# A change to a kernel

A Trainium2 kernel in raw Bass. Each change is traced through the code before it is run; then its result is given, and at the end why.

## The inputs

From the reference program:

~~~python
D_MODEL = 1024
BATCH = 1
SEQ = 256
DEPTH = 2
RET_HEADS = 4
RET_DK = 256
RET_DV = 512
RET_CHUNK = 128
MLA_HEADS = 8
MLA_NOPE = 128
MLA_ROPE = 64
MLA_V = 128
MLA_Q_RANK = 256
MLA_KV_RANK = 256
ATTN_Q_BLOCK = 128
MOBA_HEADS = 16
MOBA_DH = D_MODEL // MOBA_HEADS
MOBA_BLOCK = 256
MOBA_TOPK = 3
MOBA_Q_CHUNK = 32
ROPE_THETA = 10000.0
LN_EPS = 1e-5
RMS_EPS = 1e-6
NEG = -1e30
DN_ALPHA = (2.0 * DEPTH) ** 0.25
DN_BETA = (8.0 * DEPTH) ** -0.25
N_EVEN = (DEPTH + 1) // 2
N_ODD = DEPTH // 2
RET_W = RET_HEADS * RET_DV
MLA_W = MLA_HEADS * MLA_V
MOBA_W = MOBA_HEADS * MOBA_DH
EVEN_SPLITS = (RET_HEADS * RET_DK, RET_HEADS * RET_DK, RET_W, RET_W,
               MLA_Q_RANK, MLA_KV_RANK, MLA_ROPE, MLA_W)
EVEN_IN = sum(EVEN_SPLITS)
ODD_SPLITS = (MOBA_W, MOBA_W, MOBA_W, MOBA_W)
ODD_IN = sum(ODD_SPLITS)
DEPTH_2 = 1
CHUNK = 64
ATT_HEADS = 8
ATT_HEAD_DIM = 64
ATT_WIDTH = ATT_HEADS * ATT_HEAD_DIM
N_PREV_CHUNKS = 8
BAND_CHUNKS = N_PREV_CHUNKS + 1
SSD_CONV = 4
def setup_inputs(seed=0):
    out = dict(first_inputs(seed))
    for name, value in second_inputs(seed + 1).items():
        if name != "x":
            out[name + "_2"] = value
    return out
def setup_inputs(seed=0):
    import zlib
    import numpy as np
    out = dict(_drawn_inputs(seed))
    spreads = {}
    factors = {'q_norm_even': 8.0, 'kv_norm_even': 8.0, 'rel_bias_2': 8.0, 'conv_b_2': 6.454}
    for name, (base, spread) in spreads.items():
        noise = np.random.default_rng([zlib.crc32(name.encode()), seed]).standard_normal(out[name].shape)
        drawn = base * np.exp(spread * noise) if base else spread * noise
        out[name] = __import__('jax').numpy.asarray(drawn.astype(out[name].dtype))
    for name, factor in factors.items():
        out[name] = (out[name] * factor).astype(out[name].dtype)
    return out
~~~

## The kernel

This version passes the check below. Parts that the changes do not touch are left out, as marked.

~~~python
from contextlib import ExitStack
import numpy as np
import concourse.bass as bass
from concourse import mybir
F32 = mybir.dt.float32
F32R = mybir.dt.float32r
I32 = mybir.dt.int32
ALU = mybir.AluOpType
ACT = mybir.ActivationFunctionType
AX = mybir.AxisListType.X
P = 128
S = 256
D = 1024
T = S // P
KD = D // P
NCOL = 512
NEG = -1e30
LN_EPS = 1e-5
RMS_EPS = 1e-6
DN_ALPHA = 4.0 ** 0.25
RET_HEADS, RET_DK, RET_DV = 4, 256, 512
MLA_HEADS, NOPE, ROPE = 8, 128, 64
MOBA_HEADS, DH = 16, 64
BAND_HEADS = 8
SSD_HEADS, SSD_P, SSD_N, SSD_G = 16, 64, 128, 2
CONV_DIM = 1536
CONV_TILES = CONV_DIM // P
TAPS = 4
REL_CLIP = 256
D_FF = 4096
FF_CHUNKS = D_FF // NCOL
RQ, RK, RV, RG, MQ, MKR, MG = 0, 1024, 2048, 4096, 6144, 6656, 6720
SQ, SK, SV, SZ, SX, SDT = 0, 512, 1024, 1536, 2560, 4096
C_ID, C_TRI, C_ONES, C_MASK = 0, 128, 256, 384
C_QN, C_KVN, C_LNG, C_LNB, C_MIX, C_MLP, C_SSDN = 768, 770, 772, 788, 804, 812, 820
C_CONV = 829
C_DT, C_A, C_SKIP = 889, 905, 921
C_END = 937
E_FRET, E_FROPE, E_SIGN, E_END = 256, 257, 258, 259
RAW_SLOTS = 3
WARM = 9
BUSY_MIX = (5, 1)
LAG = 3
HALF = 1024
SLACK = 128
# ... lines 46 to 51 stand in the diff
    i = np.arange(P)
    table = np.zeros((P, C_QN), np.float32)
    table[:, C_ID:C_ID + P] = np.eye(P)
    table[:, C_TRI:C_TRI + P] = i[:, None] <= i[None, :]
    table[:, C_ONES:C_ONES + P] = 1.0
    causal = np.where(i[None, :] <= i[:, None], 0.0, NEG)
    table[:, C_MASK:C_MASK + P] = causal
    table[:, C_MASK + 2 * P:C_MASK + 3 * P] = causal
    decay = np.zeros((P, RET_HEADS, 3, P), np.float32)
    for h in range(RET_HEADS):
        log_g = np.log(1.0 - 2.0 ** (-5.0 - h))
        rel = i[None, :] - i[:, None]
        diag = np.where(rel >= 0, np.exp(log_g * np.maximum(rel, 0)), 0.0)
        decay[:, h, 0] = diag
        decay[:, h, 1] = np.exp(log_g * (rel + P))
        decay[:, h, 2] = diag
    decay *= RET_DK ** -0.5
    return table, decay.reshape(P, -1)
def angle_table(positions):
    i = np.arange(P)
    table = np.zeros((P, E_END), np.float32)
    table[:, 0:S] = np.broadcast_to(np.asarray(positions, np.int32).reshape(1, S), (P, S)).view(np.float32)
    line = np.linspace(0.0, 1.0, P, dtype=np.float32)
    table[:, E_FRET] = np.float32(1.0) / np.power(np.float32(10000.0), line)
    half = np.arange(0, ROPE, 2, dtype=np.float32) / np.float32(ROPE)
    table[:, E_FROPE] = np.tile(np.float32(1.0) / np.power(np.float32(10000.0), half), P // (ROPE // 2))
    table[:, E_SIGN] = np.where(i % ROPE < ROPE // 2, -1.0, 1.0)
    return table
def columns(inputs):
# ... lines 81 to 111 left out
def plan(w):
# ... lines 113 to 117 left out
    def rows(ap, k0, nk, c0, cols):
        return ap[k0 * P:(k0 + nk) * P, c0:c0 + cols].rearrange("(k p) n -> p k n", p=P)
    def load(c, ap, k0, nk, c0, cols=NCOL, order=None, acts_k0=None, src=None, width=None):
        p = Piece(c, src if src is not None else rows(ap, k0, nk, c0, cols), nk,
                  k0 if acts_k0 is None else acts_k0, width or cols, order, cols)
# ... lines 123 to 126 left out
    def whole(c, ap, c0, order=None):
        for k0 in range(0, KD, 4):
            load(c, ap, k0, 4, c0, order=order)
    def step(*s):
        steps.append(s)
    step("turn_x", 0)
    for n, c0 in enumerate((RQ, RQ + NCOL, RK, RK + NCOL)):
        c = chunk("feat", "x", NCOL, "rotate", rot=n, table=0, dst=4 * n)
        load(c, w["w_in_even"], 0, 4, c0, order="pairs")
        if n == 0:
            step("angles", 0)
        load(c, w["w_in_even"], 4, 4, c0, order="pairs")
# ... lines 139 to 181 left out
    for n in range(2):
        c = chunk("feat", "ranks", NCOL, "copy_feat", dst=("R3", n * 1024))
        load(c, None, 0, 2, 0, src=[uq[:, k, 4 * n:4 * n + 4, 0:NOPE] for k in range(2)], acts_k0=0)
        step("epi", c)
        if n == 1:
            step("rope", c_pe)
        c = chunk("feat", "ranks", NCOL, "copy_feat", dst=("R3", 2048 + n * 1024))
        load(c, None, 0, 2, 0, src=[ukv[:, k, 4 * n:4 * n + 4, 0:NOPE] for k in range(2)], acts_k0=2)
        step("epi", c)
    def mla_values(n):
        c = chunk("tok", "ranks", NCOL, "copy_tok", dst=("R1", 1024, 2048 + n * NCOL))
        load(c, None, 0, 2, 0, src=[ukv[:, k, 4 * n:4 * n + 4, NOPE:] for k in range(2)], acts_k0=2)
        step("epi", c)
    def by_halves(make):
        rest = []
        def one():
            at = len(steps)
            make()
            rest.extend(steps[at + 1:])
            p = steps[at][1]
            del steps[at + 1:]
            p.split = True
            rest.insert(0, ("rest", p))
        def two():
            steps.extend(rest)
        return [one, two]
    def pipeline(first, count, per_unit, between):
        assert max(between) <= count + LAG + 1
        def values_at(m):
# ... lines 211 to 228 stand in the diff
                step("values", first + m)
                step("gate", UNIT[first + m])
                if m == count - 1:
                    step("low", UNIT[first + m])
            for m in range(per_unit - 1, count - 1, per_unit):
                if n == values_at(m) + 1:
                    step("low", UNIT[first + m])
            if n < count:
                step("normalise", first + n)
            for f in between.get(n, ()):
                f()
                if n < count and steps[-1][0] == "epi":
                    after.append(steps.pop())
    ys = [chunk("tok", "cat", NCOL, "residual", n=n) for n in range(2)]
    order = [(k0, n) for k0 in range(0, 24, 4) for n in range(2)]
    out_piece = [lambda k0=k0, n=n: load(ys[n], w["w_out_even"], k0, 4, n * NCOL) for k0, n in order]
    mla_values(0)
    between = {0: [lambda: mla_values(1)]}
    between.update({n: [out_piece[n - 1]] for n in range(1, 9)})
    for n, f in enumerate(by_halves(out_piece[8]) + by_halves(out_piece[9]), 9):
        between[n] = [f]
    pipeline(0, MLA_HEADS, 1, between)
    last_two = []
    for f in out_piece[10:12]:
        f()
        last_two.append(steps.pop()[1])
    def halves_of(make, ap, c0, order=None):
        made = []
        def half(k0):
            if k0 == 0:
                made.append(make())
            load(made[0], ap, k0, 4, c0, order=order)
# ... lines 261 to 263 left out
    def moba_part(part, n):
        c0 = 1024 * part + n * NCOL
        if part < 2:
            return halves_of(lambda: chunk("feat", "x", NCOL, "rotate", rot=part, table=1, dst=8 * part + 4 * n),
                             w["w_in_odd"], c0)
        if part == 2:
            return halves_of(lambda: chunk("tok", "x", NCOL, "copy_tok", dst=("R1", 1024, n * NCOL)), w["w_in_odd"], c0)
        return halves_of(lambda: chunk("feat", "x", NCOL, "silu_feat", dst=("R1", 2048 + n * 1024)), w["w_in_odd"], c0)
# ... lines 272 to 276 left out
    (_, first), (_, second), v_end = steps[at:]
    del steps[at:]
    first.home, second.home = "R3", "R1"
    step("weights", first)
# ... lines 281 to 287 left out
    for s in (("tokens", (last_two[1], 1, 0, 3)), ("turn_rows", (0, 0)), ("tokens", (last_two[1], 1, 3, 4)), ("turn_rows", (0, 1)),
              ("part", (first, 0, 0, 4)), ("part", (second, 0, 0, 3)), ("turn_rows", (1, 0)), ("part", (second, 0, 3, 4)), ("turn_rows", (1, 1)),
              ("part", (first, 1, 0, 4)), ("part", (second, 1, 0, 4)), v_end):
        step(*s)
    for part in (0, 1, 3):
        for half, f in enumerate(moba_part(part, 0)):
# ... lines 294 to 305 left out
    def last_pieces():
# ... lines 307 to 313 left out
        for m in range(2):
            for i, name in enumerate(("sides", "out")):
# ... lines 316 to 330 left out
    between = {n: [f] for n, f in enumerate(whole_ones + half_ones)}
    between[3].insert(0, lambda: rope_of(0, 1))
    between[6].insert(0, lambda: rope_of(1, 1))
    for n, m in ((13, 0), (15, 1)):
        for i, f in enumerate(by_halves(lambda m=m: moba_out(0, m, 4))):
# ... lines 336 to 408 left out
    for n, k0, m in ((0, 4, 0), (2, 4, 1), (4, 8, 0), (6, 8, 1)):
        for i, f in enumerate(by_halves(lambda k0=k0, m=m: second_out(k0, m))):
# ... lines 411 to 414 left out
    pipeline(24, BAND_HEADS, 2, between)
# ... lines 416 to 440 left out
UNIT = {a: a if a < 8 else (8 + (a - 8) // 2 if a < 24 else 16 + (a - 24) // 2) for a in range(32)}
LAST_OF_UNIT = {u: max(a for a in UNIT if UNIT[a] == u) for u in range(20)}
def cat_place(u):
    return ("cat", 16 + u) if u < 8 else ("cat2", u - 8 if u < 16 else u - 16)
def build(nc, w, out):
# ... lines 446 to 452 left out
    turn = 0
    for c in sorted(chunks, key=lambda c: order[c.n]):
        if c in down:
            c.pair, c.turn = 2 + down.index(c), None
        elif c.info.get("aside"):
            c.pair, c.turn = 2, None
        else:
            c.pair, c.turn = turn % 2, turn
            turn += 1
    by_turn = {c.turn: c for c in chunks if c.turn is not None}
# ... lines 463 to 470 left out
    with ExitStack() as ctx:
# ... lines 472 to 493 left out
        turned = sb("turned", [P, TURNED, 3 * P])
# ... lines 495 to 507 left out
        acc = ctx.enter_context(nc.psum_tensor("acc", [P, 4, 2, 512], F32))
        aux = acc[:, 2:4].rearrange("p a b n -> p (a b) n")
        ident = cst[:, C_ID:C_ID + P]
# ... lines 511 to 525 left out
        bias = zb[:, 2048:4096].rearrange("p (h n) -> p h n", h=BAND_HEADS)
# ... lines 527 to 541 left out
        names = ("tables_landed", "decay_landed", "x_landed", "early_landed", "raw_rest0", "raw_rest1", "warm_ready", "x_lo_last", "gb_landed", "bias_landed",
# ... lines 543 to 547 left out
                 "negmax_ready", "exp_ready", "probs_ready", "probs_turned", "turned_copied", "values_ready",
                 "out_read", "cat_hi_ready", "cat_lo_ready", "var_ready", "rstd_ready", "normed_turned",
# ... lines 550 to 556 left out
        def due(name, value):
            return sems[name], value
        block = ctx.enter_context(nc.Block())
        class Own:
            def __init__(self, eng, name):
                self.eng, self.name, self.counts, self.last = eng, name, {}, None
            def __call__(self, ins, name=None):
                name = name or self.name
                self.counts[name] = self.counts.get(name, 0) + 1
                self.last = (name, self.counts[name])
                ins.then_inc(sems[name], 1)
            def wait(self):
                self.eng.wait_ge(sems[self.last[0]], self.last[1])
        def backwards(h, n):
            return bass.AP(zb, 2048 + h * S + n - 1, [[4096, P], [-1, n]])
        for p in pieces:
            if p.home is None:
# ... lines 574 to 582 left out
        def place(p, e, low):
            if p.home in (0, 1):
                return p.off + e + (p.off + e) // HALF * SLACK + p.shift[low]
            return p.off + e
        def weights_of(p):
            def tiles(low, b):
                return [b[:, place(p, k * p.cols, low):place(p, k * p.cols, low) + p.cols] for k in range(p.nk)]
            return [tiles(low, b) for low, b in enumerate(room_of(p))]
        def split_views(p, k0, k1):
            r = raw[:, p.slot, k0 * p.raw // p.nk:k1 * p.raw // p.nk]
            ats = [place(p, k0 * p.cols, low) for low in range(2)]
# ... lines 594 to 621 left out
        count = 0
        for p in pieces:
            count += p.full and pool_share(p) in (0, 1, REST)
            n_first[p.n] = count
# ... lines 626 to 637 left out
        def room_free(eng, p):
            if p is by_rows[0]:
                eng.wait_ge(*due("scores_ready", MLA_HEADS))
            if p is by_rows[1]:
                eng.wait_ge(*due("values_ready", MLA_HEADS))
                eng.wait_ge(*due("out_read", MLA_HEADS))
        def hi_first(eng, own, n):
            p = pieces[n]
            eng.wait_ge(raw_landed[p.slot], 16 * p.loads)
            if p.full:
                slot_free(eng, n, True)
                for r, hi, _ in split_views(p, 0, p.nk // 2):
                    ins = eng.activation(hi, r, ACT.Copy)
                own(ins, "hi_half")
        def hi_rest(eng, own, n):
# ... lines 653 to 656 left out
            for r, hi, _ in split_views(p, p.nk // 2 if p.full else 0, p.nk):
                ins = eng.activation(hi, r, ACT.Copy)
# ... lines 659 to 684 left out
        for at, p in enumerate(loading):
# ... lines 686 to 703 left out
        waiting = {at for at, (s0, s1) in enumerate(zip(steps, steps[1:])) if s0[0] in ("piece", "rest") and s1[0] in ("scores", "ssd_cb")}
# ... lines 705 to 723 left out
        def rot_dst(c, n):
            if c.info["dst"] is not None:
# ... lines 726 to 729 left out
        by = lambda e, f=None: [c.read_count for c in chunks if c.epilogue == e and (f is None or f(c))]
# ... lines 731 to 735 left out
        def epi_dst(c):
            i = c.info["dst"]
            if c.layout == "tok":
                r, width, c0 = i
                if r == "R1" and width == 2048:
                    return R1[:, :].rearrange("p (t n) -> p t n", t=T)[:, :, c0:c0 + NCOL]
                if width == 2048:
                    return region[r][:, :].rearrange("p (t n) -> p t n", t=T)[:, :, c0:c0 + NCOL]
                base = (c0 // 2048) * 2048 if width == 1024 else 2048
                v = region[r][:, base:base + T * width].rearrange("p (t n) -> p t n", t=T)
                return v[:, :, c0 - base:c0 - base + c.width]
            r, c0 = i
            return region[r][:, c0:c0 + 1024].rearrange("p (b n) -> p b n", b=2)
        @block.sync
        def _(sp):
# ... lines 751 to 754 left out
            def swap(c):
                pr, m = rot_products(rot_n[c.n]), 1 if c.width == P else 4
                sp.wait_ge(*due("acc_read_act", c.read_count))
                for q in range(4):
                    sp.dma_start(pr[32 * (q ^ 1):32 * (q ^ 1) + 32, 1, 0:m, :], pr[32 * q:32 * q + 32, 0, 0:m, :]).then_inc(rot_swapped[rot_n[c.n] % 2], 16)
            for p in loading:
# ... lines 761 to 781 left out
                for i, src in enumerate(p.srcs):
# ... lines 783 to 800 left out
        def _(pe):
# ... lines 802 to 833 left out
            def keep_busy(bank, count):
                for _ in range(count):
                    ins = pe.matmul(bank[:, 0:S], ident, cst[:, 0:S], start=True, stop=True)
                own(ins)
            def product(p, part=None):
# ... lines 839 to 842 left out
                if p is c.pieces[0]:
# ... lines 844 to 847 left out
                    if c.turn is not None and c.turn >= 2:
                        before = by_turn[c.turn - 2]
# ... lines 850 to 871 left out
            def products_of(p, ks):
# ... lines 873 to 884 left out
                first, last = p is c.pieces[0], p is c.pieces[-1]
# ... lines 886 to 891 left out
                for k in ks:
                    start, stop = first and k == 0, last and k == p.nk - 1
# ... lines 894 to 899 left out
                    if c.layout == "tok":
                        for t in range(T):
# ... lines 902 to 905 left out
                            ins = pe.matmul(o, xl, wh[k], start=False, stop=stop or (t == 1 and k == p.nk - 1 and p is down[1].pieces[-2]))
# ... lines 907 to 921 left out
            def products_of_tokens(p, t, k0=0, k1=4):
# ... lines 923 to 926 left out
                for k in range(k0, k1):
# ... lines 928 to 930 left out
                    start, stop = p is c.pieces[0] and k == 0, p is c.pieces[-1] and k == p.nk - 1
# ... lines 932 to 954 left out
            def rows_of(p, t, k0, k1):
                c = p.chunk
                hi, lo = acts[c.acts]
                if p is c.pieces[0] and t == 0:
                    before = by_turn[c.turn - 2]
# ... lines 960 to 965 left out
                if p.order == "beside":
                    for h in range(2):
                        for x in (hi, lo):
                            for j in range(4):
                                k = 4 * h + j
                                ins = pe.matmul(acc[32 * j:32 * j + 32, c.pair, 0, ts], w_hi[:, p.home, place(p, 0, 0) + 32 * k:place(p, 0, 0) + 32 * k + 32].bitcast(F32), x[:, k, ts].bitcast(F32),
                                                start=(h == 0 and x is hi), stop=(h > 0 and x is lo), skip_group_check=True)
                else:
                    wh, wl = weights_of(p)
                    o = acc[:, c.pair, t, 0:p.cols]
                    for k in range(k0, k1):
# ... lines 977 to 979 left out
                        start, stop = p is c.pieces[0] and k == 0, p is c.pieces[-1] and k == p.nk - 1
# ... lines 981 to 985 left out
                elif k1 == p.nk and p is c.pieces[-1] and c.acts == "cat2":
                    own(ins, "mix_used")
            def mix_turn(t):
# ... lines 989 to 992 left out
                for h in range(2):
                    pe.wait_ge(*due("mix_scaled", 2 * t + h + 1))
                    for k in range(4 * h, 4 * h + 4):
                        ins = pe.transpose(aux[:, k // 2, (k % 2) * P:(k % 2 + 1) * P], rows[:, k * P:(k + 1) * P], ident)
                        if k % 2:
                            own(ins, "mix_turned")
                pe.wait_ge(*due("acc_read_dve", by_turn[v_piece.chunk.turn - 2].read_count))
                if t:
                    state["x"] += 1
            def part(p, t, k0, k1):
                c = p.chunk
                if t == 0 and p is c.pieces[0]:
                    before = by_turn[c.turn - 2]
# ... lines 1006 to 1010 left out
            def turn_rows(t, h):
                pe.wait_ge(*due("rows_done" if h else "rows_half", t + 1))
                for k in range(4 * h, 4 * h + 4):
                    ins = pe.transpose(aux[:, 2 * t + h, (k % 4) * P:(k % 4 + 1) * P], res[:, t, k * P:(k + 1) * P], ident)
# ... lines 1015 to 1026 left out
            def turn_tokens(src, per_bank_signal, tiles=range(KD)):
                for f in tiles:
                    for t in range(T):
                        ins = pe.transpose(aux[:, f // 2, (f % 2) * S + t * P:(f % 2) * S + (t + 1) * P],
                                           src[:, t, f * P:(f + 1) * P], ident)
# ... lines 1032 to 1050 left out
            for s in steps:
# ... lines 1052 to 1070 left out
                elif kind == "ret_scores":
# ... lines 1072 to 1081 left out
                    for j, (o0, i0, n) in enumerate(((0, 0, S), (S, P, P))):
                        for t in range(2):
                            ins = pe.matmul(aux[:, 0, o0:o0 + n], k[:, 2 * h + t, j * P:(j + 1) * P],
                                            q[:, 2 * h + t, i0:i0 + n], start=(t == 0), stop=(t == 1))
                    own(ins, "ret_scored")
                elif kind == "ret_values":
# ... lines 1088 to 1092 left out
                    pr = probs[:, h % 2, :]
                    vs = slice(h * RET_DV, (h + 1) * RET_DV)
                    pe.matmul(aux[:, 2, :], pr[:, 0:P], v_ret[:, 0, vs], start=True, stop=True)
                    pe.matmul(aux[:, 3, :], pr[:, P:2 * P], v_ret[:, 0, vs], start=True, stop=False)
                    pe.matmul(aux[:, 3, :], pr[:, 2 * P:3 * P], v_ret[:, 1, vs], start=False, stop=True).then_inc(sems["ret_summed"], 1)
                elif kind == "ret_turn":
                    h = i
                    gate = R2[:, :].rearrange("p (t n) -> p t n", t=T)
# ... lines 1101 to 1103 left out
                    for half in range(2):
# ... lines 1105 to 1109 left out
                        for f in range(2):
                            for t in range(T):
                                c0 = h * RET_DV + (2 * half + f) * P
                                ins = pe.transpose(aux[:, 1 - half, f * S + t * P:f * S + (t + 1) * P], gate[:, t, c0:c0 + P], ident)
                        own(ins, "ret_turned")
                elif kind == "scores":
# ... lines 1116 to 1129 left out
                        pe.wait_ge(*due("acc_read_act", MOBA_COPIES + 1 + 3 + 2))
                        pe.wait_ge(*due("normed_lo", 4))
                    if a:
                        pe.wait_ge(*due("negmax_ready", a))
                    blocks = ((0, 0, P), (P, P, S))
                    if a < 8:
                        for h in (a, a + 1):
                            qn = R3[:, h * S:(h + 1) * S]
                            kn = R3[:, 2048 + h * S:2048 + (h + 1) * S]
                            for o0, q0, n in blocks:
                                pe.matmul(aux[:, 3 * (h % 2), o0:o0 + n], qn[:, q0:q0 + P], kn[:, 0:n],
                                          start=(o0 == 0), stop=False, skip_group_check=True)
                    for o0, q0, n in blocks:
                        for h in (a, a + 1):
                            r = 64 * (h % 2)
                            o = aux[:, 3 * (h % 2), o0:o0 + n]
                            if a < 8:
                                ins = pe.matmul(o, q_pe[r:r + 64, a // 2, q0:q0 + P], k_pe[r:r + 64, 0, 0:n],
                                                start=False, stop=(o0 > 0), tile_position=(r, 0), skip_group_check=True)
                            elif a < 24:
                                qk = R3[:, :].rearrange("p (q g s) -> p q g s", q=2, g=8)
                                ins = pe.matmul(o, qk[r:r + 64, 0, (a - 8) // 2, q0:q0 + P], qk[r:r + 64, 1, (a - 8) // 2, 0:n],
                                                start=True, stop=True, tile_position=(r, 0))
                            else:
                                qk = R3[:, 0:2048].rearrange("p (q g s) -> p q g s", q=2, g=4)
                                ins = pe.matmul(o, qk[r:r + 64, 0, (a - 24) // 2, q0:q0 + P], qk[r:r + 64, 1, (a - 24) // 2, 0:n],
                                                start=True, stop=True, tile_position=(r, 0))
                            if o0:
                                own(ins, "scores_ready")
# ... lines 1159 to 1169 stand in the diff
                    pe.wait_ge(*due("turned_copied", a + 1))
                    if a:
                        pe.wait_ge(*due("out_read", a))
                    else:
                        pe.wait_ge(*due("acc_read_act", MLA_COPIES))
                    tp = turned[:, a % TURNED, :]
                    v, vs = R1[:, 2048:4096].rearrange("p (t n) -> p t n", t=T), slice(a * P, (a + 1) * P)
                    o = aux[:, 2, (a % 2) * S:(a % 2 + 1) * S]
                    pe.matmul(o, v[:, 0, vs], tp[:, 0:S], start=True, stop=False, skip_group_check=True)
                    pe.matmul(o[:, P:S], v[:, 1, vs], tp[:, S:3 * P], start=False, stop=True,
                              skip_group_check=True).then_inc(sems["values_ready"], 1)
                elif kind == "values" and i % 2:
                    a = i - 1
                    u = UNIT[a]
                    pe.wait_ge(*due("turned_copied", a + 2))
                    pe.wait_ge(*due("out_read", u))
                    if a % 8 == 0:
                        pe.wait_ge(*due("acc_read_act", MLA_COPIES + 3 * (a // 8) if a < 24 else MOBA_COPIES + 1 + 3 + 2 + 1))
                    if a < 24:
                        v, h0 = R1[:, 0:2048].rearrange("p (t n) -> p t n", t=T), a - 8
                    else:
# ... lines 1191 to 1197 stand in the diff
                                ins.then_inc(sems["values_ready"], 1)
                elif kind == "rank_sums":
                    pe.wait_ge(*due("squares_ready", 1))
                    pe.wait_ge(*due("ret_centred", RET_HEADS))
                    sq = R3[:, 0:1024].rearrange("p (k s) -> p k s", k=4)
                    for r in range(2):
                        for t in range(T):
                            for k in range(2):
                                ins = pe.matmul(aux[:, 2, 2 * r + t:2 * r + t + 1], sq[:, 2 * r + k, t * P:(t + 1) * P],
                                                ones[:, 0:1], start=(k == 0), stop=(k == 1))
                    own(ins, "squares_summed")
                elif kind == "rank_spread":
                    pe.wait_ge(*due("diag_ready", 1))
                    own(pe.matmul(aux[:, 3, :], ones, R3[:, 1024:1536], start=True, stop=True), "ranks_spread")
                elif kind == "dt_sum":
                    pe.wait_ge(*due("dt_copied", 1))
                    for t in range(T):
                        ins = pe.matmul(acc[:, i.pair, 1, t * SSD_HEADS:(t + 1) * SSD_HEADS], gated[:, 0, t * P:(t + 1) * P], dt_sel[:, :], start=True, stop=True)
                    own(ins, "dt_summed")
                elif kind == "ssd_cums":
                    pe.wait_ge(*due("a_ready", 1))
                    pe.wait_ge(*due("silu_ready", 2))
                    a = ssd_c[:, 2, :]
                    pe.matmul(aux[0:32, 3, P:2 * P], a, tri, start=True, stop=True)
                    pe.matmul(aux[:, 3, 0:32], tri, a, start=True, stop=True)
                    own(pe.matmul(aux[:, 3, 32:64], ones, a, start=True, stop=True), "cums_ready")
                elif kind == "ssd_cb":
                    pe.wait_ge(*due("silu_ready", 3))
                    pe.wait_ge(*due("cum_turned", 1))
                    pe.wait_ge(*due("edge_ready", 1))
                    for b, (s0, l0) in enumerate(((0, 0), (P, P), (0, P))):
# ... lines 1229 to 1233 left out
                elif kind == "ssd_xs":
                    pe.wait_ge(*due("edge_ready", 1) if i == 0 else due("cb_read", 1))
                    for f in range(8):
                        ins = pe.transpose(aux[:, 2 * i + f // 4, (f % 4) * P:(f % 4 + 1) * P], conv_out[:, f, i * P:(i + 1) * P], ident)
# ... lines 1238 to 1255 left out
        def _(act):
            own = Own(act, "act_own")
            def turned_hi(t0, gain, hi, signal):
                for b in range(4):
                    act.wait_ge(*due("normed_turned", t0 + b + 1))
                    for f in range(2):
                        k = 2 * b + f
                        ins = act.activation(hi[:, k, :], aux[:, b, f * S:(f + 1) * S], ACT.Copy, scale=gain[:, k:k + 1])
# ... lines 1264 to 1273 left out
            def last_squares(t, c0, c1, at):
                own(act.activation(scratch[:, 0:c1 - c0], res[:, t, c0:c1], ACT.Square, scale=D ** -0.5, accum_out=stats[:, at:at + 1]), "last_squared")
                own.wait()
            def row_scaled(t):
                act.wait_ge(*due("mix_r", t + 1))
                for h in range(2):
                    hs = slice(h * NCOL, (h + 1) * NCOL)
                    own(act.activation(tmp[:, t * D + h * NCOL:t * D + (h + 1) * NCOL], res[:, t, hs], ACT.Copy, scale=stats[:, 46 + t:47 + t]), "mix_scaled")
            def row_hi(t):
                for b in range(4):
                    act.wait_ge(*due("mix_turned", 4 * t + b + 1))
                    for k in range(2 * b, 2 * b + 2):
                        ins = act.activation(x_hi[:, k, t * P:(t + 1) * P], aux[:, b, (k % 2) * P:(k % 2 + 1) * P], ACT.Copy, scale=mix_col[:, k:k + 1])
                    own(ins, "mix_hi")
            for s in steps:
# ... lines 1289 to 1303 left out
                elif kind == "turn_rows":
                    t, h = i
                    act.wait_ge(*due("rows_turned", 2 * t + h + 1))
                    own(act.activation(x_hi[:, 4 * h:4 * h + 4, t * P:(t + 1) * P], aux[:, 2 * t + h, :].rearrange("p (k s) -> p k s", k=4),
                                       ACT.Copy), "rows_hi")
                elif kind == "wide_first":
                    act.wait_ge(*due("scores_ready", MLA_HEADS + MOBA_HEADS))
                    act.wait_ge(raw_landed[i.slot], 16 * i.loads)
                    (r, hi, _), = split_views(i, 0, 4)
                    own(act.activation(hi, r, ACT.Copy), "wide_first")
                elif kind == "wide_hi":
                    (r, hi, _), = split_views(i, 4, 8)
                    own(act.activation(hi, r, ACT.Copy), "hi_ready")
# ... lines 1317 to 1331 left out
                elif kind == "mlp_split":
                    for b in range(2 * i, 2 * i + 2):
                        act.wait_ge(*due("normed_turned", TURNS["mlp"] + b + 1))
                        for f in range(2):
                            k = 2 * b + f
                            ins = act.activation(x_hi[:, k, :], aux[:, b, f * S:(f + 1) * S], ACT.Copy, scale=mlp_col[:, k:k + 1])
# ... lines 1338 to 1340 left out
                elif kind == "turn_x":
                    for b in range(4):
                        act.wait_ge(x_T_landed[b], 16)
                        own(act.activation(x_hi[:, 2 * b:2 * b + 2, :], x_T[:, 2 * b:2 * b + 2, :], ACT.Copy), "x_hi_ready")
# ... lines 1345 to 1353 left out
                elif kind == "epi":
                    c = i
                    a2 = acc[:, c.pair, :, 0:c.width] if c.layout == "tok" else acc[:, c.pair, :, :]
                    if c.epilogue in ("copy_tok", "copy_feat"):
                        act.wait_ge(*due("piece_used", c.pieces[-1].n + 1))
                        scale = DH ** -0.5 if c.acts == "x" and c.info["dst"] == ("R3", 0) else 1.0
                        own(act.activation(epi_dst(c), a2, ACT.Copy, scale=scale), "acc_read_act")
# ... lines 1361 to 1363 left out
                    elif c.epilogue == "rotate" and rot_n[c.n] >= 4:
# ... lines 1365 to 1374 left out
                        own(act.activation(rot_products(n)[:, 0, 0:m, :], a4[:, 0:m, :], ACT.Copy), "acc_read_act")
                    elif c.epilogue == "keep_ranks":
                        act.wait_ge(*due("piece_used", c.pieces[-1].n + 1))
                        own(act.activation(R3[:, 0:1024].rearrange("p (b n) -> p b n", b=2), a2, ACT.Square), "squares_ready")
                        own(act.activation(R3[:, 2048:3072].rearrange("p (b n) -> p b n", b=2), a2, ACT.Copy), "acc_read_act")
                    elif c.epilogue == "conv_in":
                        act.wait_ge(*due("piece_used", c.pieces[-1].n + 1))
                        act.wait_ge(*due("pad_ready", 1))
                        for b in range(2):
                            f = c.info["dst"] + 2 * b
                            ins = act.activation(conv_in[:, f:f + 2, 3:], a2[:, b, :].rearrange("p (f s) -> p f s", f=2), ACT.Copy)
# ... lines 1386 to 1397 left out
                    elif c.epilogue == "relu2":
# ... lines 1399 to 1403 left out
                        act.wait_ge(*due("acc_read_dve", c.read_count))
                        if n >= 4:
                            act.wait_ge(*due("piece_used", ff2_used[n - 4]))
                        own(act.activation(cat2_hi[:, 4 * (n % 4):4 * (n % 4) + 4, :].rearrange("p k s -> p (k s)"), tmp[:, 1024:2048],
                                       ACT.Copy), "ff_hi")
                elif kind == "rank_spread":
                    act.wait_ge(*due("ranks_scaled", 1))
                    own(act.activation(cat_hi[:, 20:24, :].rearrange("p k s -> p (k s)"), R3[:, 2048:3072], ACT.Copy), "ranks_hi")
                elif kind == "ret_values":
                    h = i
                    gate = R2[:, :].rearrange("p (t n) -> p t n", t=T)
                    act.wait_ge(*due("ret_centred", h + 1))
                    act.wait_ge(*due("ret_rstd", h + 1))
                    for t in range(T):
                        v = gate[:, t, h * RET_DV:(h + 1) * RET_DV]
                        ins = act.activation(v, v, ACT.Copy, scale=stats[:, 40 + 2 * (h % 2) + t:41 + 2 * (h % 2) + t])
                    own(ins, "ret_scaled")
                elif kind == "ret_turn":
                    for half in range(2):
                        n = 2 * i + half
                        act.wait_ge(*due("ret_turned", n + 1))
                        own(act.activation(cat_hi[:, 2 * n:2 * n + 2, :], aux[:, 1 - half, :].rearrange("p (f s) -> p f s", f=2),
                                       ACT.Copy), "ret_hi")
                elif kind == "scores":
                    a = i
                    act.wait_ge(*due("negmax_ready", a + 1))
                    pr = probs[:, a % PROBS, :]
                    nm, sm = soft[:, a % PROBS, 0, :], soft[:, a % PROBS, 1, :]
                    act.activation(pr[:, 0:P], pr[:, 0:P], ACT.Exp, scale=-1.0, bias=nm[:, 0:1], accum_out=sm[:, 0:1])
# ... lines 1433 to 1442 stand in the diff
                    b, tile = cat_place(u)
                    if u == 8:
                        act.wait_ge(*due("acc_read_dve", Y_READS[0]))
                    if u == 16:
                        act.wait_ge(*due("acc_read_dve", Y_READS[1]))
                    own(act.activation(acts[b][0][:, tile, :], gated[:, u % 2, :], ACT.Copy), "cat_hi_ready")
                elif kind == "final":
                    act.wait_ge(*due("acc_read_dve", FINAL_READS))
                    last_squares(0, 0, NCOL, 38)
                    last_squares(1, 0, NCOL, 39)
                    act.wait_ge(*due("tokens_summed", 1))
                    last_squares(0, NCOL, D, 40)
                    act.wait_ge(*due("tokens_summed", 2))
                    last_squares(1, NCOL, NCOL + S, 41)
                    act.wait_ge(*due("gain_ready", 3))
                    act.wait_ge(*due("rstd_ready", 1))
                    for v in (tmp[:, 0:NCOL], tmp[:, NCOL:D]):
                        own(act.activation(v, v, ACT.Copy, scale=stats[:, 44:45]), "first_scaled")
                    act.wait_ge(*due("gain_ready", 4))
                    act.wait_ge(*due("rstd_ready", 2))
                    for c0 in (0, NCOL):
                        v = tmp[:, D + c0:D + c0 + S]
                        own(act.activation(v, v, ACT.Copy, scale=stats[:, 45:46]), "first_scaled")
                elif kind == "conv_end":
                    n = i
                    act.wait_ge(*due("conv_read", n + 1))
                    own(act.activation(conv_in[:, 4 * n:4 * n + 4, 0:S], conv_acc[n], ACT.Tanh), "conv_tanh")
                elif kind == "softplus":
                    act.wait_ge(*due("dt_exp_in", 1))
# ... lines 1472 to 1494 left out
        def _(dve):
# ... lines 1496 to 1547 left out
            def row_stats(src, count, at, slot):
                st = stats[:, at:at + 6 * count]
                for m in range(count):
# ... lines 1551 to 1623 left out
            def last_add(t, c0, c1, bank, signal=None):
                v = res[:, t, c0:c1]
                own(dve.scalar_tensor_tensor(v, bank, mlp_scale[:, t:t + 1], v, ALU.mult, ALU.add), signal)
# ... lines 1627 to 1642 left out
            for at, s in enumerate(steps):
# ... lines 1644 to 1667 left out
                elif kind == "epi":
                    c = i
                    a2 = acc[:, c.pair, :, :]
                    if c.epilogue == "rotate":
                        n = rot_n[c.n]
                        if n < 4:
                            dve.wait_ge(*due("piece_used", c.pieces[-1].n + 1))
                            dve.wait_ge(*due("trig_ready", c.info["table"] + 1))
                            pr = rot_products(n)
# ... lines 1677 to 1680 left out
                            first, second = a2[:, :, 0:S], a2[:, :, S:2 * S]
                            for q, (part, f) in enumerate(((first, cos), (second, sin), (second, cos), (first, sin))):
                                ins = dve.tensor_tensor(pr[:, q], part, f, ALU.mult)
# ... lines 1684 to 1750 left out
                elif kind == "rank_sums":
# ... lines 1752 to 1754 left out
                    own(dve.tensor_tensor(R3[:, 1024:1536].rearrange("p (n l) -> p n l", n=4),
                                          ident.rearrange("p (a l) -> p a l", a=1).to_broadcast([P, 4, P]),
# ... lines 1757 to 1774 left out
                elif kind == "ret_values":
                    h = i
                    gate = R2[:, :].rearrange("p (t n) -> p t n", t=T)
# ... lines 1778 to 1783 left out
                    for t in range(T):
                        v = gate[:, t, h * RET_DV:(h + 1) * RET_DV]
# ... lines 1786 to 1797 left out
                elif kind == "scores":
                    a = i
                    pr = probs[:, a % PROBS, :]
                    dve.wait_ge(*due("scores_ready", a + 1))
                    if a >= PROBS:
                        dve.wait_ge(*due("probs_turned", a - PROBS + 1))
                    nm = soft[:, a % PROBS, 0, :]
                    bank = aux[:, 3 * (a % 2), 0:3 * P]
                    if a < 24:
                        less, added = -((NOPE + ROPE) ** -0.5 if a < 8 else DH ** -0.5), (causal[:, 0:P], causal[:, P:])
                    else:
                        dve.wait_ge(*due("bias_landed", 16 * BAND_HEADS))
                        dve.wait_ge(*due("half_ready", 1))
                        less, added = -1.0, (backwards(a - 24, P), backwards(a - 24, S))
                    own(dve.tensor_tensor_reduce(pr[:, 0:P], bank[:, 0:P], added[0], less, -2 * NEG, ALU.add, ALU.min, nm[:, 0:1]))
                    own(dve.tensor_tensor_reduce(pr[:, P:], bank[:, P:], added[1], less, -2 * NEG, ALU.add, ALU.min, nm[:, 1:2]), "negmax_ready")
                    if held_low:
                        low_of(*held_low)
                        held_low = None
                elif kind == "normalise":
                    a = i
                    pr = probs[:, a % PROBS, :]
                    sm = soft[:, a % PROBS, 1, :]
                    dve.wait_ge(*due("exp_ready", a + 1))
                    own(dve.reciprocal(sm, sm))
                    own.wait()
                    own(dve.tensor_scalar(pr[:, 0:P], pr[:, 0:P], sm[:, 0:1], None, ALU.mult))
                    own(dve.tensor_scalar(pr[:, P:], pr[:, P:], sm[:, 1:2], None, ALU.mult), "probs_ready")
                elif kind == "gate":
                    u = i
                    dve.wait_ge(*due("values_ready", LAST_OF_UNIT[u] + 1))
# ... lines 1829 to 1835 stand in the diff
                            dve.wait_ge(*due("acc_read_dve", GATE_READS[u // 8]))
                        if u == 8 + 4:
                            dve.wait_ge(*due("acc_read_dve", GATE_READS[2]))
                        own(dve.scalar_tensor_tensor(gated[:, u % 2, :], o, 0.5, g, ALU.mult, ALU.mult), "out_read")
                    else:
                        own(dve.tensor_copy(gated[:, u % 2, :], o), "out_read")
                elif kind == "low":
                    u = i
                    b, tile = cat_place(u)
                    dve.wait_ge(*due("cat_hi_ready", u + 1))
                    dve.wait_ge(*due("out_read", u + 1))
                    own(dve.tensor_tensor(acts[b][1][:, tile, :], gated[:, u % 2, :], acts[b][0][:, tile, :].bitcast(F32),
                                      ALU.subtract), "cat_lo_ready")
                elif kind == "first_rows":
                    last_two = i
                    dve.wait_ge(*due("x_landed", 16))
                    dve.wait_ge(*due("tokens_used", 1))
                    first_add(0, 0)
                    row_part(0, 0)
                    dve.wait_ge(*due("tokens_used", 2))
                    first_add(1, 0)
                    row_part(1, 0)
                    first_moments(0)
                    first_norm(0)
                    dve.wait_ge(*due("piece_used", last_two[0].n + 1))
                    first_add(0, 1)
                    rows_lo(0, 0)
                    row_part(0, 1)
                    rows_lo(0, 1)
# ... lines 1865 to 1874 left out
                elif kind == "wide_first":
                    dve.wait_ge(*due("scores_ready", MLA_HEADS + MOBA_HEADS))
# ... lines 1877 to 1884 left out
                elif kind == "mix_rows":
# ... lines 1886 to 1913 left out
                    own(dve.tensor_reduce(dt_sel[:, :], ident.rearrange("p (g h) -> p h g", h=SSD_HEADS), AX, ALU.add))
                    own(dve.tensor_scalar(conv_c[:, :, :], conv_c[:, :, :], 0.5, None, ALU.mult), "pad_ready")
                    dve.wait_ge(*due("bias_landed", 16 * BAND_HEADS))
# ... lines 1917 to 2047 left out
                elif kind == "final":
                    dve.wait_ge(*due("gb_landed", 80))
                    dve.wait_ge(*due("rstd_ready", 2))
                    for c0 in (S, NCOL + S):
                        own(dve.scalar_tensor_tensor(tmp[:, D + c0:D + c0 + S], res[:, 1, c0:c0 + S], stats[:, 45:46], R2[:, c0:c0 + S], ALU.mult, ALU.mult),
                            "final_ready")
        @block.gpsimd
        def _(pool):
# ... lines 2056 to 2083 left out
            for s in steps:
# ... lines 2085 to 2092 left out
                elif kind == "epi" and i.epilogue == "rotate":
                    c = i
                    n = rot_n[c.n]
                    pr, o = rot_products(n), rot_dst(c, n)
                    if n < 4:
                        pool.wait_ge(*due("acc_read_dve", c.read_count))
                        own(pool.tensor_tensor(o[:, :, 0, :], pr[:, 0], pr[:, 1], ALU.subtract))
                        own.wait()
                        own(pool.tensor_tensor(o[:, :, 1, :], pr[:, 2], pr[:, 3], ALU.add), "rot_ready")
# ... lines 2102 to 2104 left out
                    if c.info["dst"] is None:
                        pool.wait_ge(*due("ret_turned", 8))
                    m = 1 if c.width == P else 4
                    own(pool.tensor_tensor(o, pr[:, 0, 0:m, :], trig[:, 1, 1:2, :].to_broadcast([P, m, S]), ALU.mult), "rope_cos")
# ... lines 2109 to 2115 left out
                elif kind == "weights":
                    if i is by_rows[0]:
# ... lines 2118 to 2140 left out
                elif kind == "low" and i == MLA_HEADS - 1:
                    pool.wait_ge(*due("scores_ready", MLA_HEADS))
                    gains(0)
                elif kind == "gate" and i == 10:
                    pool.wait_ge(*due("rope_ready", 6))
                    gains(1)
                elif kind == "low" and i == 8:
                    pool.wait_ge(*due("acc_read_dve", Y_READS[0]))
                    table = w["rel_bias_2"]
                    for h in range(BAND_HEADS):
# ... lines 2151 to 2209 left out
~~~

## The check

Each version is built for the chip and then run in the instruction-level simulator with its race detector on. The run must end, and the outputs must be finite and agree with the reference within bounds. A version can fail by a data race, a semaphore race, a deadlock, NaN or inf, wrong values, a read of memory that it has not written, or a refusal by the build. The simulator fills memory that was never written with NaN and refuses most reads of bytes that still belong to an earlier tile. The race detector takes semaphore waits and drains, with what follows from them, as order. Queue order serves between TensorE's matmuls and transposes, except in the row-tile case below; on another engine it does not order a compute instruction's write after an earlier compute instruction's read, whatever the distance. It also counts as data races, when nothing orders them, two engines on one PSUM bank and 32-partition quadrant, reads included; two matmuls from different row tiles of one tiling mode into one bank and quadrant; and two Pool instructions in which different Q7 cores both read or both write the same 16 partitions, the cores being counted from each operand's start partition. A wait on an engine's compute instruction covers its earlier compute instructions. Most reads of SBUF or PSUM bytes last written under another tensor's name are refused, padding included.

## Change 1, to the kernel above

~~~diff
--- before.py
+++ after.py
@@ -46,6 +46,7 @@
 REST = 3
 PROBS = LAG + 2
 TURNED = 4
+PENDING = {first + m: 1 if m > 1 and m + LAG < count else 0 for first, count in ((8, 16), (24, 8)) for m in range(1, count, 2)}
 TWO_PI = 2.0 * np.pi
 PI_SAFE = 3.1415925
 def shape_tables():
@@ -211,18 +212,24 @@
             return m + LAG + 2 if per_unit == 2 and m + LAG + 2 < count else m + LAG + 1
         after = []
         for n in range(count + LAG + 2):
+            done = None
+            if per_unit == 2:
+                if n % 2 == 0 and 0 <= n - LAG - 1 < count:
+                    step("turn", first + n - LAG - 1)
+                    step("turn", first + n - LAG)
+                for m in range(1, count, 2):
+                    if n == values_at(m):
+                        step("values", first + m)
+                        done = m
             if n < count:
                 step("scores", first + n)
             steps.extend(after)
             after = []
-            if per_unit == 2:
-                for m in range(1, count, 2):
-                    if n == values_at(m):
-                        step("values", first + m)
-                        step("gate", UNIT[first + m])
-                        if m == count - 1:
-                            step("low", UNIT[first + m])
-            if 0 <= n - LAG < count:
+            if done is not None:
+                step("gate", UNIT[first + done])
+                if done == count - 1:
+                    step("low", UNIT[first + done])
+            if per_unit == 1 and 0 <= n - LAG < count:
                 step("turn", first + n - LAG)
             m = n - LAG - 1
             if per_unit == 1 and 0 <= m < count:
@@ -1159,11 +1166,16 @@
                 elif kind == "turn":
                     a = i
                     pe.wait_ge(*due("probs_ready", a + 1))
-                    if a:
+                    if a and (a < MLA_HEADS or a % 2 == 0):
                         pe.wait_ge(*due("turned_copied", a))
                     pr = probs[:, a % PROBS, :]
-                    for o0, c0 in ((0, 0), (P, P), (2 * P, 2 * P)):
-                        ins = pe.transpose(aux[:, 1, o0:o0 + P], pr[:, c0:c0 + P], ident)
+                    if a >= MLA_HEADS and a % 2:
+                        pe.wait_ge(*due("out_read", UNIT[a] - PENDING[a]))
+                        to = ((1, 3 * P), (2, 0), (2, P))
+                    else:
+                        to = ((1, 0), (1, P), (1, 2 * P))
+                    for c, (bank, o0) in enumerate(to):
+                        ins = pe.transpose(aux[:, bank, o0:o0 + P], pr[:, c * P:(c + 1) * P], ident)
                     own(ins, "probs_turned")
                 elif kind == "values" and i < 8:
                     a = i
@@ -1191,7 +1203,7 @@
                         v, h0 = R3[:, 2048:3072].rearrange("p (t n) -> p t n", t=T), a - 24
                     for t in range(2):
                         for h in range(2):
-                            o = aux[64 * h:64 * h + 64, 2, (u % 2) * S + t * P:(u % 2 + 1) * S]
+                            o = aux[64 * h:64 * h + 64, 2, S + t * P:2 * S]
                             tp = turned[:, (a + h) % TURNED, 0:S] if t == 0 else turned[:, (a + h) % TURNED, S:3 * P]
                             ins = pe.matmul(o, v[:, t, (h0 + h) * DH:(h0 + h + 1) * DH], tp, start=(t == 0), stop=(t == 1), skip_group_check=True)
                             if t:
@@ -1433,10 +1445,15 @@
                     own(act.activation(pr[:, P:], pr[:, P:], ACT.Exp, scale=-1.0, bias=nm[:, 1:2], accum_out=sm[:, 1:2]), "exp_ready")
                 elif kind == "turn":
                     a = i
-                    act.wait_ge(*due("probs_turned", a + 1))
-                    if a >= TURNED:
+                    paired = a >= MLA_HEADS
+                    act.wait_ge(*due("probs_turned", a + 2 if paired and a % 2 == 0 else a + 1))
+                    if paired and a % 2:
+                        act.wait_ge(*due("values_ready", a - 1))
+                    elif a >= TURNED:
                         act.wait_ge(*due("values_ready", a - TURNED + 1))
-                    own(act.activation(turned[:, a % TURNED, :], aux[:, 1, 0:3 * P], ACT.Copy), "turned_copied")
+                    o0 = 3 * P if paired and a % 2 else 0
+                    own(act.activation(turned[:, a % TURNED, :], aux[:, 1:3, :].rearrange("p b n -> p (b n)")[:, o0:o0 + 3 * P], ACT.Copy),
+                        "turned_copied")
                 elif kind == "gate":
                     u = i
                     act.wait_ge(*due("out_read", u + 1))
@@ -1829,7 +1846,13 @@
                     if u >= 2:
                         dve.wait_ge(*due("cat_hi_ready", u - 1))
                         dve.wait_ge(*due("cat_lo_ready", u - 1))
-                    o = aux[:, 2, (u % 2) * S:(u % 2 + 1) * S]
+                    if u >= MLA_HEADS:
+                        last = LAST_OF_UNIT[u]
+                        later = 2 if last + LAG + 2 < 24 or 24 <= last < 24 + BAND_HEADS - LAG - 2 else 0
+                        dve.wait_ge(*due("turned_copied", last + 1 + later))
+                        o = aux[:, 2, S:2 * S]
+                    else:
+                        o = aux[:, 2, (u % 2) * S:(u % 2 + 1) * S]
                     if u < 16:
                         g = R1[:, u * S:(u + 1) * S] if u < 8 else R1[:, 2048 + (u - 8) * S:2048 + (u - 7) * S]
                         if u == 0 or u == 8:
~~~

### Trace

1. Hunks.
- `PENDING`: a table over odd heads (a = 9..23, 25..31).
- `pipeline`: in the two-head pipelines, turns are issued in pairs at even n, then values, then scores. Gate and final low come after scores.
- PE `turn`: odd a ≥ 8 writes bank 1 columns 384..511 and bank 2 columns 0..255, waiting on `out_read`. The `turned_copied` wait is dropped for odd a.
- PE `values` (paired): output is always bank 2, columns 256..511.
- ACT `turn`: for a ≥ 8, even waits on `probs_turned` a+2, odd on `values_ready` a-1. The read spans banks 1 and 2.
- DVE `gate`: new `turned_copied` wait, and the fixed half for u ≥ 8.

2. Schedule for count 16, first 8. `values_at(m)` is m+5 while that is below 16, else m+4.
- Turns: n=4 gives m=0,1; n=6 gives 2,3; n=14 gives 10,11; n=16 gives 12,13; n=18 gives 14,15.
- Values: m=1 at n=6, 3 at 8, 9 at 14, 11 at 15, 13 at 17, 15 at 19. The loop reaches n=20.
- Count 8: turns at n=4,6,8,10; values m=1 at 6, 3 at 7, 5 at 9, 7 at 11; the loop reaches 12.

Every head is turned once and before its values.

3. `PENDING`: count 16 gives m=1:0, m=3..11:1, m=13:0, m=15:0. Count 8 gives 0,1,0,0. All odd keys exist. `LAG` is defined above it.

4. Can an odd turn overwrite bank 2 while a gate still reads it? The wait is `due("out_read", UNIT[a] - PENDING[a])`.
- a=9: 8, all MLA gates.
- a=11 (n=6, before values of unit 8): 8, and nothing newer has been written.
- a=13 (n=8): 9, gate 8 done, with unit 9 values issued after it.
- a=19 (n=14): 12, units through 11; unit 12 values follow.
- a=21 (n=16): 14, including unit 13, whose values ran at n=15.
- a=23: 15.
- Band: a=25:16, a=27:16 (unit 16 values follow at n=6), a=29:18 (unit 17 ran at n=7), a=31:19.

Each number matches the last values issued before that turn.

5. Can PE values write bank 2 while ACT reads the odd turn there? At n=6 PE issues turns 10, 11, then values of unit 8, which wait only `turned_copied` 10. That leaves copy 11 pending, and it reads bank 2. ACT's odd copy has `act.wait_ge(*due("values_ready", a - 1))`, which is 10 for a=11. Count: 8 from MLA, and unit 8 adds two, so 10 means unit 8 is finished. a=13 needs 12 (unit 9), a=19 needs 18 (unit 12), a=21 needs 20 (unit 13), a=27 needs 26 (unit 16), a=29 needs 28 (unit 17). Thus values precede the copy, and the next unit's values wait `turned_copied` a+2. No overlap on that bank.

6. Two readers, DVE gate and ACT copy, on bank 2: the Trainium skill's PSUM page counts read against read as a collision. Gate 8: last=9, 14<24, later=2, so `turned_copied` ≥ 12, after copy 11. last=17: 22<24, so 20, covering copy 19. last=19: 24<24 is false, so 20; the next odd turn (21) waits `out_read` 14, after this gate. Band: last=25 waits 28, covering copy 27. last=27 fails `< 27`, so 28, and turn 29 waits `out_read` 18. The later ones follow the same pairing. Closed on both sides.

7. Bank 1: even ACT copies wait `probs_turned` a+2, so both transposes have finished before ACT reads bank 1. Can the next even turn hit a bank still read? It waits `turned_copied` a, which covers both copies of the preceding pair, in banks 1 and 2. The odd turn follows it on the same queue.

8. First use of bank 2 by turn 9 instead of by values: earlier readers there include ACT's `turn_rows` copy. Turn 9 waits `probs_ready` 10. DVE reached it after `exp_ready` 10, issued by ACT after its earlier copies, so the chain covers both engines. Turn 25 has the same chain with 26.

9. `turned` slots: ACT even a=12 waits `values_ready` 9; slot 0 was last read by head 8, whose final matmul gives 9. a=10 waits 7, for head 6. Odd waits are stronger: a=13 asks 12 where 10 suffices. `probs` slots: m=5 at n=5 needs m=0 turned (n=4); m=6 at n=6 needs m=1 (n=4); m=7 needs m=2 (n=6); m=8 needs m=3 (n=6). None waits on a later turn.

10. Deadlock walk at n=6. ACT: copy 10, copy 11 (blocked on unit 8 values), then exp 14. PE: turn 10, 11, values 8 (needs `turned_copied` 10 from n=4 and `out_read` 8), scores 14. DVE: scores 14, then gate 8 (`turned_copied` 12), then normalise 14. PE's values need nothing ACT has behind copy 11, except possibly `acc_read_act` when a % 8 == 0. At n=8, turn 13 needs gate 8, already free to run. At n=16, turn 21 needs gate 13, from n=15. No cycle in these.

11. That `acc_read_act` wait now sits before `steps.extend(after)`, so an epi deferred from the previous n would lie behind copy a+3 on ACT.
- a=8 asks MLA_COPIES+3; `v_end` is placed before the pipeline, and scores 8 already need q and k.
- a=16 (n=14) asks +6; `moba_out` halves hold n=13..16, so an epi popped at n=13 is not the V copy on the printed keys.
- a=24 asks one more than the scores' wait; the placing of that copy is left out. `second_out` halves fill n=0..7.

Nothing printed puts it at n=5.

12. `waiting` looks for a piece directly followed by scores; at even n the follower is now a turn. Its uses are left out.

13. Values and shapes. Odd order: c=0 to bank 1 at 384, c=1 to bank 2 at 0, c=2 at 128; the merged view [384:768] reads them in that order. The merge of b and n is contiguous, 512 per bank. The Advanced Details page allows one instruction to read several PSUM banks. Each transpose stays in one bank. Values with `start` clear bits over bank 2 but not data, so turn 11's transposed columns survive; the transposes were complete writes and nothing accumulates on them. t=0 writes 256..511, t=1 adds 384..511, with no transpose between. Gate reads 256..511, both halves of partitions.

14. MLA path: `paired` is false, offset 0, same wait numbers, and `a < MLA_HEADS` keeps the turn wait. `turned` 0..383 is read from bank 1 as before.

15. Weighing: the riskiest new access is ACT's copy of an odd turn from bank 2 beside PE values and the DVE gate. It is closed against the values by `values_ready` a-1 and the next unit's wait on `turned_copied` a+2, and against the gates by the gate's `turned_copied` last+1+later or the odd turn's `out_read`. The residual risk is a deadlock through the unprinted epi positions. The forecast is a pass.

Verdict before the run: it passes the check (chance of passing: 80 in 100).

### Result

The version passed the check. It also gave the right result on a Trainium2 chip.

## Why change 1 passed

A near version failed with a data race:

~~~text
PsumBankConflict: PSUM bank conflict (core 0): DVE READ(acc) and the earlier PE WRITE(acc) both use PSUM bank 6, partitions 0-31, and nothing orders them: the earlier instruction is PE instruction #2484 and engine DVE is only synchronized with PE instructions through #2466.
Prior Instruction I-3710 :  PE Matmult out=[dt.float32@acc_set+3200:[[4096, 128], [1, 128]]] in=[dt.float32@cst_set:[[937, 128], [1, 128]], dt.float32@probs_set+640:[[1920, 128], [1, 128]]] start_tensor_calc=True stop_tensor_calc=True is_transpose=True tile_size=(128, 128) tile_position=(0, 0)  update:S[probs_turned]++1
[cut]
~~~

From that version to this one:

~~~diff
--- before.py
+++ after.py
@@ -47,4 +47,5 @@
 PROBS = LAG + 2
 TURNED = 4
+PENDING = {first + m: 1 if m > 1 and m + LAG < count else 0 for first, count in ((8, 16), (24, 8)) for m in range(1, count, 2)}
 TWO_PI = 2.0 * np.pi
 PI_SAFE = 3.1415925
@@ -1170,5 +1171,5 @@
                     pr = probs[:, a % PROBS, :]
                     if a >= MLA_HEADS and a % 2:
-                        pe.wait_ge(*due("out_read", UNIT[a] - (0 if a in (MLA_HEADS + 1, 23, 25, 23 + BAND_HEADS) else 1)))
+                        pe.wait_ge(*due("out_read", UNIT[a] - PENDING[a]))
                         to = ((1, 3 * P), (2, 0), (2, P))
                     else:
~~~

The deciding rule is from the check, and the skill's PSUM page agrees: two engines on one bank and quadrant need an order. Paired units now gate from one fixed half of `aux` bank 2, and the odd turn writes the other half of that bank. The easiest place to break is therefore an odd turn against an earlier unit's gate, which `pe.wait_ge(*due("out_read", UNIT[a] - PENDING[a]))` orders.

The near version subtracted 1 for every odd head but 9, 23, 25 and 31, so heads 21 and 29 waited for 13 and 17. Near the end, `values_at` moves values one trip earlier: unit 13 at n=15, before turn 21 at n=16; unit 17 at n=7, before turn 29 at n=8. Those gates were left pending. Of the copies, gate 13 waits only for `turned_copied` 20, and the unit 13 values it waits for come before turn 21 on PE, so nothing ordered it with turn 21. `PENDING` gives 0 for both, making the waits 14 and 18.

The message fits head 21: `acc_set+3200` is `aux` bank 2 (bank 6) at column 128, the third block, and `probs_set+640` is slot 1, 21 % 5. Of the two heads whose wait differs, 29 uses slot 4. The DVE read is likely gate 13's. The same conflict for head 29 is not run.

The trace in hindsight. The cause was reached. Step 4 decided it: it gave "a=21 (n=16): 14, including unit 13" and 18 for a=29, exactly the two counts that the near version had too low. Step 6 supplies the other side, `turned_copied` 20 for gate 13.

One line of step 1 is false as worded: "The `turned_copied` wait is dropped for odd a"; it is dropped only for odd a of 8 and above, as step 14 then says. Step 12's "at even n the follower is now a turn" is likewise too wide: no turn is issued before n=4, so at n=2 the follower is still scores. The other counts agree on recount. Step 15 names the ACT copy as the riskiest access, while the near failure lay in step 4's.

Step 11 rests on left-out lines for the epilogue positions and step 12 on those for `waiting`; the pass settles the deadlock doubt for this build.

To carry over. When software-pipelined work shares a PSUM bank with an earlier stage's readers, recount each wait at the trips where the schedule shifts at the end, since a constant lag that fits the middle can fall one short there.
